# A change to a kernel

A Trainium2 kernel in raw Bass. Each change is traced through the code before it is run; then its result is given, and at the end why.

## The inputs

From the reference program:

~~~python
D_MODEL = 1024
BATCH = 1
SEQ = 256
DEPTH = 1
DEC_BATCH = 8
DEC_SEQ = 4
PAST_LEN = 2048
PAGE_SIZE = 128
DN_HEADS = 4
DN_DK = 128
DN_DV = 128
DN_KEY = DN_HEADS * DN_DK
DN_VAL = DN_HEADS * DN_DV
DN_CONV = 4
DN_CONV_DIM = 2 * DN_KEY + DN_VAL
DN_CHUNK = 64
SSM_INNER = D_MODEL
SSM_HEADDIM = 64
SSM_HEADS = SSM_INNER // SSM_HEADDIM
SSM_GROUPS = 2
SSM_STATE = 128
SSM_CONV = 4
SSM_CONV_DIM = SSM_INNER + 2 * SSM_GROUPS * SSM_STATE
SSM_CHUNK = 64
MOE_GROUPS = 4
MOE_PER_GROUP = 8
MOE_EXPERTS = MOE_GROUPS * MOE_PER_GROUP
MOE_TOPK = 2
MOE_FF = D_MODEL // 4
EPS = 1e-6
IN_SIZES = (DN_CONV_DIM, DN_VAL, DN_HEADS, DN_HEADS,
            SSM_CONV_DIM, SSM_INNER, SSM_HEADS,
            D_MODEL, D_MODEL)
D_IN_PROJ = sum(IN_SIZES)
kernel_name = 'hybrid_gdn_ssd_hmoe_adaln_step'
~~~

The reference program's inputs, by name, type and shape:

~~~text
x_prompt: float32 [1, 256, 1024]
x_sample: float32 [8, 4, 1024]
c_prompt: float32 [1, 1024]
c_sample: float32 [8, 1024]
state_dn_conv: float32 [1, 8, 3, 1536]
state_dn_rec: float32 [1, 8, 4, 128, 128]
state_ssm_conv: float32 [1, 8, 3, 1536]
state_ssm_rec: float32 [1, 8, 16, 64, 128]
w_ada: float32 [1, 1024, 6144]
b_ada: float32 [1, 6144]
norm_mix_w: float32 [1, 1024]
w_in: float32 [1, 1024, 6680]
dn_conv_w: float32 [1, 4, 1536]
dn_A_log: float32 [1, 4]
dn_dt_bias: float32 [1, 4]
dn_norm_w: float32 [1, 128]
w_dn_out: float32 [1, 512, 1024]
ssm_conv_w: float32 [1, 4, 1536]
ssm_conv_b: float32 [1, 1536]
ssm_A_log: float32 [1, 16]
ssm_dt_bias: float32 [1, 16]
ssm_D: float32 [1, 16]
ssm_norm_w: float32 [1, 1024]
w_ssm_out: float32 [1, 1024, 1024]
w_out: float32 [1, 1024, 1024]
norm_ffn_w: float32 [1, 1024]
w_group_router: float32 [1, 1024, 4]
b_group_router: float32 [1, 4]
w_expert_router: float32 [1, 1024, 32]
b_expert_router: float32 [1, 32]
w_exp_gate: float32 [1, 32, 1024, 256]
w_exp_up: float32 [1, 32, 1024, 256]
w_exp_down: float32 [1, 32, 256, 1024]
w_ada_final: float32 [1024, 2048]
b_ada_final: float32 [2048]
final_norm_w: float32 [1024]
~~~

## The kernel

This version passes the check below. Parts that the changes do not touch are left out, as marked.

~~~python
from contextlib import ExitStack
import concourse.bass as bass
from concourse import mybir
F32 = mybir.dt.float32
I32 = mybir.dt.int32
ALU = mybir.AluOpType
ACT = mybir.ActivationFunctionType
AX = mybir.AxisListType
P = 128
D = 1024
KT = D // P
SEQ = 256
NB, NT = 8, 4
SMP = NB * NT
TOK = SEQ + SMP
# ... lines 16 to 18 left out
NC = 1 + NB
CPAD = 32
DH = 4
SH = 16
HD = 64
NG = DH + SH
QKV = 1536
NQ = QKV // P
NU = 2 * NQ
# ... lines 28 to 32 left out
ADA_N = 512
# ... lines 34 to 41 left out
ST = SLOTS // P
ESLOT = 4
ETURN = 2 * ESLOT
EXW = 3 * D * FF // P
# ... lines 46 to 54 left out
def hybrid_step(nc, T, O):
    ctx = ExitStack()
    with ctx:
        def sb(name, shape, dt=F32):
            return ctx.enter_context(nc.sbuf_tensor(name, shape, dt))
        sems = {}
        def S(name):
            if name not in sems:
                sems[name] = ctx.enter_context(nc.semaphore(name))
            return sems[name]
        ident = sb("ident", [P, P])
        ones = sb("ones", [P, P])
        tri = sb("tri", [P, P])
        neg = sb("neg", [P, P])
        tri_s = sb("tri_s", [SMP, SMP])
# ... lines 70 to 75 stand in the diff
        xT = sb("xT", [P, KT, TOK])
        modT = sb("modT", [P, 64, NC])
        colA = sb("colA", [P, A_ROWS])
        colB = sb("colB", [P, B_ROWS])
        scl = sb("scl", [P, KT, NC])
        gsm = sb("gsm", [P, 3, 24])
# ... lines 82 to 84 left out
        wsm = sb("wsm", [P, KT, 24])
        c_new = sb("c_new", [P, NU, 27])
        MIX = 28970
        NA = MIX + (NU + ZT) * TOK
        arena = sb("arena", [P, NA])
        def carve(at, *shape, parts=P):
            n = 1
            for d in shape:
                n *= d
            assert at + n <= NA, (at, shape)
            ap = arena[0:parts, at:at + n]
            if len(shape) == 2:
                ap = ap.rearrange("p (a b) -> p a b", b=shape[1])
            if len(shape) == 3:
                ap = ap.rearrange("p (a b c) -> p a b c", b=shape[1], c=shape[2])
            return ap, at + n
        CO, at = carve(MIX, NU, TOK)
        ZC, at = carve(at, ZT, TOK)
        at = 0
        ada_ring, w_ring = [], []
        for _ in range(2):
            v, at = carve(at, KT, ADA_N)
            ada_ring.append(v)
        for _ in range(2):
            v, at = carve(at, KT, WN)
            w_ring.append(v)
        cst, _ = carve(KT * ADA_N, NU, P, parts=27)
        U, at = carve(at, NU, ROW)
        cv_at = at
        cv, at = carve(at, NQ, CROW)
        dn_halo, q = carve(cv_at, QKV, parts=NB * HALO)
        ssm_halo, q = carve(q, QKV, parts=NB * HALO)
        tabA, q = carve(q, P, parts=A_ROWS)
        tabB, q = carve(q, P, parts=B_ROWS)
        c_tok, _ = carve(at, D, parts=NC)
        HN, at = carve(at, KT, TOK)
        sq, _ = carve(at, KT, TOK)
        x_tok, at = carve(at, 3, D)
# ... lines 123 to 128 stand in the diff
        YI, _ = carve(at, 2, 512)
        EB, at = carve(at, 8, P)
        Qd, at = carve(at, DH, P)
        CBd, _ = carve(at, 8, P)
        Lt, at = carve(at, DH, P)
        Mk, at = carve(at, DH, P)
        CE, _ = carve(at, 8, P)
        CE_s, _ = carve(at, NB, SMP)
        Y, at = carve(at, DH, P)
        Yt, at = carve(at, DH, P)
        Wt, at = carve(at, DH, P)
        kTok, at = carve(at, DH, P)
        vTok, at = carve(at, DH, P)
        Yt_c, Y_c, Mk_c, L_c = (m[:, :, c:c + HF] for m in (Yt, Mk) for c in (0, HF))
        R, at = carve(at, DH, P)
        xdt, at = carve(at, 8, HD)
        xw, at = carve(at, 8, HD)
# ... lines 146 to 156 stand in the diff
        Km, at = carve(at, NB, DH, SMP)
        q = at - NB * DH * SMP - 2 * DH * P - 2 * NB * P - P
        CBd2, q = carve(q, 8, P)
        CE2, q = carve(q, 8, P)
        Rs, _ = carve(at - NB * DH * SMP, DH, P)
        o_s, _ = carve(at - NB * DH * SMP, DH, SMP)
        Sd, at = carve(at, DH, P)
        hT, at = carve(at, SH, HD)
        w_dn, at = carve(0, DH, D)
        w_so, at = carve(at, KT, D)
        w_o, at = carve(at + 2 * 8 * P, KT, D)
        merged, at = carve(at, KT, TOK)
        mtmp, at = carve(at, 2, TOK)
        assert at <= MIX
        at = 0
# ... lines 172 to 177 left out
        H2, at = carve(at, KT, TOK)
        XsT, at = carve(2 * EXW, KT, SLOTS)
        ys_at = at
        YsT, at = carve(at, KT, SLOTS)
        tok_at = at
        h2_tok, at = carve(at, 3, D)
        Pm, at = carve(at, 3, SLOTS)
        iota, at = carve(at, SLOTS)
# ... lines 186 to 201 left out
        Ys, _ = carve(2 * EXW, ST, D)
# ... lines 203 to 207 left out
        y_fin, _ = carve(ys_at, KT, TOK)
        o_tok, _ = carve(0, 3, D)
# ... lines 210 to 215 left out
        bias_row = sb("bias_row", [P, NG])
        alog_row = sb("alog_row", [P, NG])
        dcol = sb("dcol", [SH, NC])
        sp = sb("sp", [P, 3, NG])
        t1 = sb("t1", [P, 3, NG])
        t2 = sb("t2", [P, 3, NG])
        G = sb("G", [P, 3, NG])
        csum = sb("csum", [P, 3, NG])
        ecs = sb("ecs", [P, 3, NG])
        dte = sb("dte", [P, 3, NG])
# ... lines 226 to 231 left out
        ps = ctx.enter_context(nc.psum_tensor("ps", [P, 8, 512], F32))
        def heads(i, n, cols, parts=P, width=P):
            k = -(-n * width // 512)
            v = ps[0:parts, i:i + k, :].rearrange("p a (h c) -> p (a h) c", c=width)
            return v[:, 0:n, 0:cols]
# ... lines 237 to 299 left out
        def tail_pe(e):
            mm, tr = nc.tensor.matmul, nc.tensor.transpose
# ... lines 302 to 380 left out
            with e.Fori(0, E // ETURN) as i:
                bounds = [e.value_load(tab[0:1, 0, bass.ds(i * ETURN, 1)], min_val=0, max_val=5 * E - 1)]
                for s in range(ETURN):
# ... lines 384 to 387 left out
                    with e.Fori(bounds[s], bounds[s + 1]) as c:
# ... lines 389 to 396 left out
                        tr(ps[:, 1, 0:P], h_row[:], ident[:, :]).then_inc(S("h_mm"), 1)
# ... lines 398 to 441 left out
        def tail_act(e, inverse_root, prompt_modulated):
# ... lines 443 to 450 left out
            for t, (o, p) in enumerate(TILES):
                for half in range(2):
                    e.wait_ge(S("h2t_mm"), 2 * t + half + 1)
                    act(h2_tok[0:p, t, half * 512:(half + 1) * 512], ps[0:p, 2 + 2 * t + half if t < 2 else 6 + half, :],
                        ACT.Copy).then_inc(S("h2_tok"), 1)
# ... lines 456 to 458 left out
            for k in range(KT):
                e.wait_ge(S("xs_mm"), k + 1)
                b = 4 + 2 * (k % 2)
                act(XsT[:, k, 0:PAIRS], ps[:, b:b + 2, :].rearrange("p a n -> p (a n)")[:, 0:PAIRS], ACT.Copy).then_inc(S("xs"), 1)
# ... lines 463 to 466 left out
            def result_copied(n):
                e.wait_ge(S("yrow_mm"), n + 1)
                e.wait_ge(S("ys_w"), n + 1)
                act(y_col.rearrange("p m n -> p (m n)"), ps[:, 3, :], ACT.Copy).then_inc(S("y_col"), 1)
            with e.Fori(0, E // ETURN) as i:
                first = e.value_load(tab[0:1, 0, bass.ds(i * ETURN, 1)], min_val=0, max_val=5 * E - 1)
                for s in range(ETURN):
                    end, slot = expert_end(e, i, s)
                    with e.Fori(first, end) as c:
                        off = window(e, c, first, slot)
                        e.wait_ge(S("gu_mm"), c + 1)
                        act(xwin, XsT[:, :, bass.ds(off, CW)], ACT.Copy).then_inc(S("xwin"), 1)
# ... lines 479 to 482 left out
                        act(hact[:].rearrange("p f n -> p (f n)"), ps[:, 1, 0:P], ACT.Copy).then_inc(S("hact"), 1)
# ... lines 484 to 487 left out
            for s in range(ST):
                w = min(P, PAIRS - s * P)
                for half in range(2):
                    i = 2 * s + half
                    e.wait_ge(S("ys_mm"), i + 1)
                    act(Ys[0:w, s, half * 512:(half + 1) * 512], ps[0:w, 4 + i % 4, :], ACT.Copy).then_inc(S("ys"), 1)
# ... lines 494 to 499 left out
            for t, (o, p) in enumerate(TILES):
                for half in range(2):
                    i = 2 * t + half
                    e.wait_ge(S("ot_mm"), i + 1)
                    act(o_tok[0:p, t, half * 512:(half + 1) * 512], ps[0:p, 2 + i, :], ACT.Copy).then_inc(S("o_tok"), 1)
        def tail_dve(e, link, norm_scale, modulated, samples_modulated):
            v = nc.vector
            tt, ts, stt = v.tensor_tensor, v.tensor_scalar, v.scalar_tensor_tensor
            for m in range(KT):
# ... lines 509 to 514 left out
                tt(merged[:, m, :], mtmp[:, 0, :], mtmp[:, 1, :], ALU.add).then_inc(S("merged"), 1)
            def gated_add(m, src, gate, sem):
# ... lines 517 to 522 left out
                tt(xT[:, m, SEQ:TOK], xT[:, m, SEQ:TOK], mtmp[:, 0, 0:SMP], ALU.add).then_inc(S(sem), 1)
# ... lines 524 to 618 left out
        def _(e):
            def load(dst, src, s):
                e.dma_start(dst, src).then_inc(S(s), 16)
            stores = [0]
            def store(dst, src):
                e.dma_start(dst, src).then_inc(S("stored"), 16)
# ... lines 625 to 678 left out
            for h in range(DH):
                load(Sin[:, h], T["state_dn_rec"][0, :, h].rearrange("b k v -> k b v"), "sin_ld")
            hs_in = T["state_ssm_rec"][0].rearrange("b h p n -> (h p) b n")
            hs_out = O["ssm_rec_s"][0].rearrange("b h p n -> (h p) b n")
            e.wait_ge(S("cstate"), NU // 4)
            for name, c0 in (("dn_conv", 0), ("ssm_conv", NQ)):
                store(O[name + "_p"][0, 0], cst[0:3, c0:c0 + NQ, :].rearrange("p a b -> p (a b)"))
                store(O[name + "_s"][0].rearrange("b t c -> (b t) c"),
# ... lines 687 to 705 stand in the diff
            store(O["dn_rec_p"][0, 0].rearrange("h k v -> k h v"), Sd)
            e.wait_ge(S("ht_out"), 2)
            store(O["ssm_rec_p"][0, 0].rearrange("(j a) p n -> (a p) j n", a=2), hT_out)
            tail_loads(e, load, store)
            e.wait_ge(S("stored"), 16 * stores[0])
        @block.gpsimd
        def _(e):
            n = [0]
            def link(ins):
                n[0] += 1
                ins.then_inc(S("pool_chain"), 1)
                e.wait_ge(S("pool_chain"), n[0])
            g = nc.gpsimd
            tail_pool_early(e, link)
            def select(ap, pattern, base, mult, op=ALU.is_ge, fill=0.0):
                link(g.affine_select(out=ap, in_=ap, pattern=pattern, base=base, channel_multiplier=mult,
                                     compare_op=op, fill=fill))
# ... lines 723 to 730 left out
            select(tri[:], [[1, P]], 0, -1)
            link(g.memset(neg[:], 0.0))
            select(neg[:], [[1, P]], 0, -1, fill=NEG)
            for m, start, fill in ((tri_s, 1.0, 0.0), (neg_s, 0.0, NEG)):
                link(g.memset(m[:], start))
                select(m[:], [[1, SMP]], 0, -1, fill=fill)
                select(m[:].rearrange("p (b t) -> p b t", t=NT), [[-NT, NB], [0, NT]], 0, 1, fill=fill)
            link(g.memset(same_s[:], 1.0))
            select(same_s[:].rearrange("p (b t) -> p b t", t=NT), [[-NT, NB], [0, NT]], 0, 1)
            select(same_s[:].rearrange("p (b t) -> p b t", t=NT), [[NT, NB], [0, NT]], NT - 1, -1)
# ... lines 741 to 746 stand in the diff
                odd = level[:, l, :].rearrange("p (n c s) -> p n c s", c=2, s=s)[:, :, 1, :]
                link(g.memset(odd, 1.0))
                select(odd, [[-2 * s, P // (2 * s)], [0, s]], 0, 1)
                select(odd, [[2 * s, P // (2 * s)], [0, s]], s - 1, -1)
# ... lines 751 to 753 left out
            g.affine_select(out=hv, in_=hv, pattern=[[-2, KT], [-1, 2], [0, HD]], base=0, channel_multiplier=1,
# ... lines 755 to 757 left out
            for b in range(NB):
                c0 = SROW + b * STEP + NT
# ... lines 760 to 765 left out
            for b in range(NB):
                c0 = SEQ + b * NT
                link(g.tensor_copy(out=Km[:, b, :, b * NT:(b + 1) * NT], in_=CO[:, DH:2 * DH, c0:c0 + NT]))
# ... lines 769 to 794 stand in the diff
                l = tr(ps[:, 1, k * NC:(k + 1) * NC], c_tok[:, k * P:(k + 1) * P], ident[0:NC, 0:NC])
            l.then_inc(S("first_mm"), 1)
            e.wait_ge(S("tab_ld"), 16 * 10)
            tr(ps[:, 0, 0:A_ROWS], tabA, ident[0:A_ROWS, 0:A_ROWS])
            tr(ps[:, 0, 128:128 + B_ROWS], tabB, ident[0:B_ROWS, 0:B_ROWS]).then_inc(S("first_mm"), 1)
# ... lines 800 to 805 left out
            def ada_transposed(slot, bank):
                tr(ps[:, bank, P:2 * P], mod_rows[:, slot, :], ident[:, :]).then_inc(S("mod_mm"), 1)
# ... lines 808 to 831 left out
            for i, halo in enumerate((dn_halo, ssm_halo)):
                for m in range(NQ):
                    l = tr(ps[:, 2 + i, m * 24:(m + 1) * 24], halo[:, m * P:(m + 1) * P], ident[0:24, 0:24])
                l.then_inc(S("halo_mm"), 1)
            e.wait_ge(S("hn"), 1)
            e.wait_ge(S("x_mod"), KT)
# ... lines 838 to 844 stand in the diff
            def project(i, first):
                for sl in range(2):
# ... lines 847 to 849 left out
                    for m in range(2):
                        for k in range(KT):
                            l = mm(ps[:, 2 + 2 * sl + m, 0:TOK], w_ring[sl][:, k, m * P:(m + 1) * P], HN[:, k, :],
# ... lines 853 to 865 left out
            for m in range(2 * DH):
                if m >= 2:
                    e.wait_ge(S("qk_ln"), m - 1)
                mm(ps[:, m % 2, 0:TOK], ones[:, :], sq[:, m, :], start=True, stop=True).then_inc(S("qk_mm"), 1)
            e.wait_ge(S("consts"), 2)
# ... lines 871 to 879 stand in the diff
            for j in range(KT):
                l = mm(ps[:, 7, 16 + j * NC:16 + (j + 1) * NC], head_rows[:, j, :], dcol[:], start=True, stop=True)
# ... lines 882 to 900 left out
            def ssd_front(n, t, g):
                (o, p), (bc, bb, cb, cs, bx, by, bh, bm) = TILES[t], (SSD_S if t == 2 else SSD_P)[0]
                U_ = tri if p == P else tri_s
                B_, C_ = CO[:, 20 + g, o:o + p], CO[:, 22 + g, o:o + p]
                for h in range(8):
                    l = mm(heads(cs, 8, p)[:, h], G[0:p, t, DH + 8 * g + h:DH + 8 * g + h + 1].broadcast_to([p, P]), U_[0:p, 0:p],
# ... lines 907 to 917 stand in the diff
                    for b in range(NB):
# ... lines 919 to 925 stand in the diff
                e.wait_ge(S("s_ready"), 2 * n + g + 1)
                if t == 2:
                    e.wait_ge(S("hst"), 8 * (g + 1))
                for j in range(4):
                    for a in range(2):
                        h = 2 * j + a
                        out = heads(by, 4, p)[HD * a:HD * (a + 1), j]
                        l = mm(out, xdt[0:p, h, :], CBd_[0:p, h, 0:p], start=True, stop=(t != 1))
                        if t == 1:
                            l = mm(out, hT[:, 8 * g + h, :], CE_[:, h, :], start=False, stop=True)
                if t == 2:
# ... lines 937 to 941 left out
                    for c in range(2):
                        for j in range(4):
                            l = tr(ps[:, 6 + c, j * P:(j + 1) * P], YI[:, c, j * P:(j + 1) * P], ident[:, :])
                l.then_inc(S("y_mm"), 1)
                if t != 2:
                    mm(ps[:, bh, :], Bt[0:p, :], xw[0:p, :, :].rearrange("p a b -> p (a b)"), start=True, stop=True).then_inc(S("dh_mm"), 1)
                else:
                    e.wait_ge(S("bm"), g + 1)
# ... lines 950 to 960 stand in the diff
                e.wait_ge(S("o_sq"), n + 1)
                mm(heads(bank, DH, p), ones[:, :], sqm[:, :, 0:p], start=True, stop=True).then_inc(S("o_ms"), 1)
            def ssd_squares(n, t, g):
                p, bm = TILES[t][1], (SSD_S if t == 2 else SSD_P)[0][7][g]
                e.wait_ge(S("y_sq"), 2 * n + g + 1)
                for j in range(4):
                    l = mm(ps[:, bm, 0:p], ones[:, :], sqm[:, j, 0:p], start=(j == 0), stop=(j == 3))
                l.then_inc(S("y_ms"), 1)
            lv, mk = [0], [0]
            for n, t in enumerate(ORDER):
# ... lines 971 to 977 left out
                for h in range(DH):
                    l = mm(heads(0, DH, p)[:, h], G[0:p, t, h:h + 1].broadcast_to([p, P]), U_[0:p, 0:p], start=True, stop=True)
                l.then_inc(S("dn_sums"), 1)
                for h in range(DH):
                    mm(heads(1, DH, p)[:, h], beta[0:p, t, h:h + 1].broadcast_to([p, P]), ident[0:p, 0:p], start=True, stop=True)
                for h in range(DH):
                    k_, q_ = CO[:, DH + h, o:o + p], CO[:, h, o:o + p]
# ... lines 985 to 991 stand in the diff
                    e.wait_ge(S("km"), 1)
                    e.wait_ge(S("sin_ld"), 64)
                    for h in range(DH):
                        for b in range(NB):
                            l = mm(heads(6, DH, P, p)[:, h], Km[:, b, h, :], Sin[:, h, b, :], start=(b == 0), stop=(b == NB - 1))
# ... lines 997 to 1019 left out
                else:
# ... lines 1021 to 1056 left out
                    l.then_inc(S("wy_mm"), 1)
                    ssd_y(n, t, 1)
                    e.wait_ge(S("y_up"), lv[0] + 1)
# ... lines 1060 to 1066 stand in the diff
                bo, bs, bm = DN_S if t == 2 else DN_P
                e.wait_ge(S("vnew"), n + 1)
                for h in range(DH):
                    out = heads(bo, DH, p)[:, h]
                    l = mm(out, vnew[0:p, h, :], Qd[0:p, h, 0:p], start=True, stop=(t != 1))
                    if t == 1:
                        l = mm(out, Sd[:, h, :], qe[:, h, :], start=False, stop=True)
                if t == 2:
# ... lines 1075 to 1080 left out
                    for c in range(2):
                        for h in range(DH):
                            l = tr(ps[:, 6 + c, h * P:(h + 1) * P], YI[:, c, h * P:(h + 1) * P], ident[:, :])
                l.then_inc(S("o_mm"), 1)
                if t != 2:
                    for h in range(DH):
                        l = mm(heads(bs, DH, P)[:, h], kd[0:p, h, :], vnew[0:p, h, :], start=True, stop=True)
                    l.then_inc(S("ds_mm"), 1)
# ... lines 1089 to 1099 stand in the diff
                if t != 2:
                    o_squares(n, t, bm)
                if t == 2:
                    for g in range(2):
                        e.wait_ge(S("o_out"), n + 1)
                        if g:
                            e.wait_ge(S("y_out"), 1)
                            e.wait_ge(S("hs_new"), 4)
                        else:
                            e.wait_ge(S("sin_new"), DH)
# ... lines 1110 to 1120 left out
        def _(e):
            act = nc.scalar.activation
            n_ = [0]
            def link(ins):
                n_[0] += 1
                ins.then_inc(S("act_chain"), 1)
                e.wait_ge(S("act_chain"), n_[0])
            e.wait_ge(S("c_ld"), 32)
            act(c_tok, c_tok, ACT.Silu).then_inc(S("c_silu"), 1)
            for k in range(KT):
                e.wait_ge(S("x_mm"), k + 1)
                act(xT[:, k, :], ps[:, k % 4 + 2, 0:TOK], ACT.Copy).then_inc(S("xT"), 1)
# ... lines 1133 to 1152 left out
            def evac(i, kind, blk=True):
                for m in range(4):
                    if m == 2 and blk:
                        e.wait_ge(S("ada_mm"), i + 4)
                        act(mod_rows[:, 0, :], ps[:, 6, 0:P], ACT.Copy).then_inc(S("mod_row"), 1)
                    e.wait_ge(S("proj_mm"), i * 4 + (m + 1))
                    src = ps[:, 2 + m, 0:TOK]
                    if kind[0] == "u":
# ... lines 1161 to 1163 left out
                        act(dst[:, SROW:ROW].rearrange("p (b t) -> p b t", t=STEP)[:, :, HALO:STEP],
                            src[:, SEQ:TOK].rearrange("p (b t) -> p b t", t=NT), ACT.Copy).then_inc(S("proj_read"), 1)
# ... lines 1166 to 1168 left out
            def mod_evac(i):
                e.wait_ge(S("mod_mm"), i + 4)
                act(modT[:, bass.ds(i * 4 + 12, 4), :], ps[:, 6, P:2 * P].rearrange("p (m c) -> p m c", c=CPAD)[:, :, 0:NC],
                    ACT.Copy).then_inc(S("mod_read"), 1)
# ... lines 1173 to 1194 left out
            e.wait_ge(S("co"), NQ)
            act(sq, CO[:, 0:2 * DH, :], ACT.Square).then_inc(S("qk_sq"), 1)
# ... lines 1197 to 1210 left out
            act(EL2[:].rearrange("p a b -> p (a b)"), ps[:, 1, 0:NG * NB], ACT.Exp).then_inc(S("sums"), 1)
# ... lines 1212 to 1215 left out
            for i in range(NU // 4):
                e.wait_ge(S("cstate_mm"), i + 1)
                act(cst[:, 4 * i:4 * i + 4, :].rearrange("p a b -> p (a b)"), ps[0:27, i % 2, :], ACT.Copy).then_inc(S("cstate"), 1)
# ... lines 1219 to 1226 left out
            def ssd_decays(n, t, g):
# ... lines 1228 to 1230 left out
                if t == 2:
                    for b in range(NB):
                        e.wait_ge(S("hst_mm"), 8 * g + b + 1)
                        act(HsT[:, b, :], ps[:, 5 + b % 2, :], ACT.Copy).then_inc(S("hst"), 1)
                    e.wait_ge(S("inter_mm"), g + 2)
                    act(YI, ps[:, 6:8, :], ACT.Copy).then_inc(S("inter"), 1)
# ... lines 1237 to 1246 left out
            for n, t in enumerate(ORDER):
# ... lines 1248 to 1256 left out
                if t == 2:
                    act(Yt[0:p, :, 0:p], heads(0, DH, p, p), ACT.Copy).then_inc(S("yt"), 1)
                    e.wait_ge(S("w_mm"), 1)
                    act(Wt[0:p, :, 0:p], heads(1, DH, p, p), ACT.Copy).then_inc(S("w"), 1)
                    lv += 1
                else:
                    act(Yt_c, heads(0, DH, HF, P, HF), ACT.Copy).then_inc(S("yt"), 1)
                    for l in range(1, 7):
                        e.wait_ge(S("w_mm"), lv + 1)
                        r = slice(0 if l < 6 else HF, P)
                        act(Wt[r, :, 0:HF], ps[r, 1, 0:DH * HF].rearrange("p (h c) -> p h c", c=HF), ACT.Copy).then_inc(S("w"), 1)
# ... lines 1268 to 1274 left out
                            ssd_norm(n, t, 0)
                            ssd_bounds(n, t, 1)
# ... lines 1277 to 1283 stand in the diff
                bo, bs, bm = DN_S if t == 2 else DN_P
                if t == 2:
                    e.wait_ge(S("inter_mm"), 1)
                    act(YI, ps[:, 6:8, :], ACT.Copy).then_inc(S("inter"), 1)
# ... lines 1288 to 1302 left out
            for i in range(2):
                e.wait_ge(S("ht_mm"), i + 1)
                act(hT_out[:, 4 * i:4 * i + 4, :].rearrange("p a b -> p (a b)"), ps[:, 2 + i, :], ACT.Copy).then_inc(S("ht_out"), 1)
            tail_act(e, inverse_root, prompt_modulated)
        @block.vector
        def _(e):
            v = nc.vector
            tt, ts, stt = v.tensor_tensor, v.tensor_scalar, v.scalar_tensor_tensor
            n_ = [0]
            def link(ins):
                n_[0] += 1
                ins.then_inc(S("dve_chain"), 1)
                e.wait_ge(S("dve_chain"), n_[0])
# ... lines 1316 to 1348 left out
            modulated(HN)
            samples_modulated(HN, SHIFT1, 1)
            e.nop().then_inc(S("hn"), 1)
            for i in range(2):
                e.wait_ge(S("halo_mm"), i + 1)
                for b in range(NB):
                    l = v.tensor_copy(U[:, NQ * i:NQ * (i + 1), SROW + b * STEP:SROW + b * STEP + HALO],
                                      ps[:, 2 + i, 0:NQ * 24].rearrange("p (m r) -> p m r", r=24)[:, :, 3 * b:3 * b + 3])
                l.then_inc(S("halo_read"), 1)
# ... lines 1358 to 1365 stand in the diff
            tt(t1[:], t1[:], a, ALU.max).then_inc(S("gsm_arg"), 1)
            e.wait_ge(S("gsm_f"), 1)
            link(ts(t2[:], t1[:], 1.0, None, ALU.add))
            link(ts(sp[:], t2[:], -1.0, 1e-30, ALU.add, ALU.add))
            link(v.reciprocal(sp[:], sp[:]))
            link(tt(sp[:], sp[:], t1[:], ALU.mult))
# ... lines 1372 to 1383 left out
            tt(GM[:], G[0:SMP, 2, :].unsqueeze(2).broadcast_to([SMP, NG, NB]),
               seq_of[:].unsqueeze(1).broadcast_to([SMP, NG, NB]), ALU.mult).then_inc(S("gates"), 1)
            for first, conv in ((0, colA[:, A_CONV:A_CONV + 48]), (NQ, colB[:, B_CONV:B_CONV + 48])):
                for m in range(NQ):
# ... lines 1388 to 1393 left out
                    for i in range(1, 4):
                        l = stt(acc, u[:, i:i + CROW], conv[:, NQ * i + m:NQ * i + m + 1], acc, ALU.mult, ALU.add)
# ... lines 1396 to 1399 left out
            stt(CO[:, 0:DH, :], sq[:, 0:DH, :], P ** -0.5, CO[:, 0:DH, :], ALU.mult, ALU.mult)
            link(tt(CO[:, DH:2 * DH, :], sq[:, DH:2 * DH, :], CO[:, DH:2 * DH, :], ALU.mult))
            e.nop().then_inc(S("qk_normed"), 1)
            e.wait_ge(S("sums_mm"), 1)
# ... lines 1404 to 1413 stand in the diff
            link(v.tensor_copy(drep[:].rearrange("p a b -> p (a b)"), ps[:, 7, 16:16 + KT * NC]))
            e.nop().then_inc(S("drep"), 1)
# ... lines 1416 to 1421 left out
            def ssd_front(n, t, g):
                p, (bc, bb, cb, cs, bx, by, bh, bm) = TILES[t][1], (SSD_S if t == 2 else SSD_P)[0]
                ng = neg if p == P else neg_s
                hs = slice(DH + 8 * g, DH + 8 * g + 8)
# ... lines 1426 to 1428 left out
                for h in range(8):
                    c = DH + 8 * g + h
# ... lines 1431 to 1439 stand in the diff
                l = tt(CBd_[0:p, :, 0:p], D2[0:p, :, 0:p], ps[0:p, bc:bc + 1, 0:p].broadcast_to([p, 8, p]), ALU.mult)
                if t == 1:
                    l = tt(CE_[:, :, 0:p], EB[:, :, 0:p], CO[:, 22 + g:23 + g, o:o + p].broadcast_to([P, 8, p]), ALU.mult)
                if t == 2:
                    l = tt(CE_s.rearrange("p b (h t) -> p h b t", t=NT), EB[:, :, 0:p].rearrange("p h (b t) -> p h b t", t=NT),
                           CO[:, 22 + g, o:o + p].rearrange("p (b t) -> p b t", t=NT).unsqueeze(1).broadcast_to([P, 8, NB, NT]),
                           ALU.mult)
                l.then_inc(S("s_ready"), 1)
            def ssd_y(n, t, g):
                (o, p), ((bc, bb, cb, cs, bx, by, bh, bm), (CBd_, CE_, R_)) = TILES[t], SSD_S if t == 2 else SSD_P
                hs = slice(DH + 8 * g, DH + 8 * g + 8)
# ... lines 1451 to 1455 left out
                if t == 2:
                    for a in range(2):
                        half = slice(HD * a, HD * (a + 1))
                        for j in range(4):
                            r = R_[half, j, 0:p].rearrange("p (c b t) -> p c b t", c=2, t=NT)
                            inter = ps[half, 6:8, j * P:(j + 1) * P].rearrange("p c (b h t) -> p c b h t", h=8, t=NT)
                            l = tt(r, r, inter[:, :, :, 2 * j + a, :], ALU.add)
                    link(l)
# ... lines 1464 to 1472 stand in the diff
                    dh = heads(bh, 8, HD, P, HD)
                    if t == 0:
                        v.tensor_copy(hg, dh).then_inc(S("ht"), 1)
                    else:
                        link(tt(hg, hg, elast[:, t, hs].unsqueeze(2).broadcast_to([P, 8, HD]), ALU.mult))
                        tt(hg, hg, dh, ALU.add).then_inc(S("ht"), 1)
            def ssd_out(n, t, g):
                (o, p), R_ = TILES[t], (SSD_S if t == 2 else SSD_P)[1][2]
                e.wait_ge(S("y_root"), 2 * n + g + 1)
                for j in range(4):
                    c = B_SNORM + 4 * g + j
                    l = stt(CO[:, NQ + 4 * g + j, o:o + p], R_[:, j, 0:p], colB[:, c:c + 1], rs[:, 0, 0:p], ALU.mult, ALU.mult)
                l.then_inc(S("y_out"), 1)
            lv = [0]
            for n, t in enumerate(ORDER):
                o, p = TILES[t]
                ng = neg if p == P else neg_s
                e.wait_ge(S("dn_eb"), n + 1)
                for h in range(DH):
# ... lines 1492 to 1501 stand in the diff
                tt(Qd[0:p, :, 0:p], heads(3, DH, p, p), dec, ALU.mult)
                lo, hi = slice(0, HF), slice(HF, P)
                if t == 2:
                    def lev(l):
                        return level[0:p, l:l + 1, 0:p].broadcast_to([p, DH, p])
                    link(tt(Lt[0:p, :, 0:p], heads(1, DH, p, p), Lt[0:p, :, 0:p], ALU.mult))
                    link(tt(Y[0:p, :, 0:p], Lt[0:p, :, 0:p], lev(0), ALU.mult))
                    tt(Mk[0:p, :, 0:p], Lt[0:p, :, 0:p], lev(1), ALU.mult).then_inc(S("mk"), 1)
                    link(tt(Y[0:p, :, 0:p], ident[0:p, 0:p].unsqueeze(1).broadcast_to([p, DH, p]), Y[0:p, :, 0:p], ALU.subtract))
# ... lines 1511 to 1537 left out
                for l_ in range(1, 7 if t != 2 else 2):
# ... lines 1539 to 1545 left out
                    if t == 2:
                        tt(Y[0:p, :, 0:p], Y[0:p, :, 0:p], heads(2, DH, p, p), ALU.subtract).then_inc(S("y_up"), 1)
# ... lines 1548 to 1552 left out
                    else:
                        ts(Y[lo, :, hi], heads(2, DH, HF, P, HF)[lo], -1.0, None, ALU.mult).then_inc(S("y_up"), 1)
# ... lines 1555 to 1571 left out
                if t == 2:
                    e.wait_ge(S("inter_mm"), 1)
                    for h in range(DH):
                        tt(Sin[:, h], Sin[:, h], EL2[:, h, :].unsqueeze(2).broadcast_to([P, NB, P]), ALU.mult)
                    e.wait_ge(S("o_mm"), 1)
                    link(v.tensor_copy(out=o_s, in_=heads(bo, DH, SMP)))
                    for b in range(NB):
                        at_ = slice(b * NT, (b + 1) * NT)
                        inter = ps[:, 6 + b // 4, :].rearrange("p (h b t) -> p h b t", h=DH, b=4)[:, :, b % 4, at_]
                        l = tt(o_s[:, :, at_], o_s[:, :, at_], inter, ALU.add)
# ... lines 1582 to 1589 stand in the diff
                    if t == 0:
                        l = v.tensor_copy(Sd, heads(bs, DH, P))
                    else:
                        for h in range(DH):
                            l = stt(Sd[:, h, :], Sd[:, h, :], elast[:, t, h:h + 1], heads(bs, DH, P)[:, h], ALU.mult, ALU.add)
                    l.then_inc(S("sd_new"), 1)
                e.wait_ge(S("o_root"), n + 1)
                on = CO[:, 0:DH, o:o + p]
# ... lines 1598 to 1630 left out
~~~

## The check

Each version is built for the chip and then run in the instruction-level simulator with its race detector on. The run must end, and the outputs must be finite and agree with the reference within bounds. A version can fail by a data race, a semaphore race, a deadlock, NaN or inf, wrong values, a read of memory that it has not written, or a refusal by the build. The simulator fills memory that was never written with NaN and refuses most reads of bytes that still belong to an earlier tile.

## Change 1, to the kernel above

~~~diff
--- before.py
+++ after.py
@@ -70,6 +70,8 @@
         neg_s = sb("neg_s", [SMP, SMP])
         same_s = sb("same_s", [SMP, SMP])
         seq_of = sb("seq_of", [SMP, NB])
+        quad = sb("quad", [P, 4, 2])
+        pair = sb("pair", [P, 2])
         level = sb("level", [P, 7, P])
         head_rows = sb("head_rows", [SH, KT, P])
         eps_c = sb("eps_c", [P, 1])
@@ -123,6 +125,7 @@
         at = 0
         Sin, at = carve(at, DH, NB, P)
         Hs, at = carve(at, 4, NB, P)
+        Hs_g = (Hs, carve(0, 4, NB, P)[0])
         HsT, at = carve(at, NB, 4 * P)
         hT_out, _ = carve(at, KT, P)
         D2, at = carve(at, 8, P)
@@ -146,11 +149,9 @@
         vnew, at = carve(at, DH, P)
         kd, at = carve(at, DH, P)
         qe, at = carve(at, DH, P)
-        Bm, _ = carve(at, NB, P, parts=SMP)
-        Vm = []
-        for _ in range(2):
-            v, at = carve(at, NB, P, parts=SMP)
-            Vm.append(v)
+        Vm, at = carve(at, DH, 2, P)
+        Bm, _ = carve(at, 2, P)
+        at += NB * P
         Bt, at = carve(at, P)
         rs, at = carve(at, DH, P)
         sqm, at = carve(at, DH, P)
@@ -687,19 +688,19 @@
                       cst[3:27, c0:c0 + NQ, :].rearrange("p a b -> p (a b)"))
             e.wait_ge(S("stored"), 64)
             for j in range(4):
-                load(Hs[:, j], hs_in[j * P:(j + 1) * P], "hs_ld")
+                load(Hs_g[0][:, j], hs_in[j * P:(j + 1) * P], "hs_ld")
             for h in range(DH):
                 e.wait_ge(S("sin_new"), h + 1)
                 store(O["dn_rec_s"][0, :, h].rearrange("b k v -> k b v"), Sin[:, h])
+            e.wait_ge(S("stored"), 16 * stores[0])
+            e.wait_ge(S("hs_ld"), 64)
+            for j in range(4):
+                load(Hs_g[1][:, j], hs_in[(4 + j) * P:(5 + j) * P], "hs_ld")
             for g in range(2):
                 for j in range(4):
                     e.wait_ge(S("hs_new"), 4 * g + j + 1)
-                    e.dma_start(hs_out[(4 * g + j) * P:(4 * g + j + 1) * P], Hs[:, j]).then_inc(S("hs_stored"), 16)
-                e.wait_ge(S("hs_stored"), 64 * (g + 1))
-                if g == 0:
-                    for j in range(4):
-                        load(Hs[:, j], hs_in[(4 + j) * P:(5 + j) * P], "hs_ld")
-            e.wait_ge(S("stored"), 16 * stores[0])
+                    e.dma_start(hs_out[(4 * g + j) * P:(4 * g + j + 1) * P], Hs_g[g][:, j]).then_inc(S("hs_stored"), 16)
+            e.wait_ge(S("hs_stored"), 128)
             load(w_dn, T["w_dn_out"][0].rearrange("(k p) n -> p k n", p=P), "wout_ld")
             load(w_so, T["w_ssm_out"][0].rearrange("(k p) n -> p k n", p=P), "wout_ld")
             e.wait_ge(S("sd_new"), 2)
@@ -741,6 +742,12 @@
             link(g.memset(seq_of[:], 1.0))
             select(seq_of[:], [[-NT, NB]], 0, 1)
             select(seq_of[:], [[NT, NB]], NT - 1, -1)
+            link(g.memset(quad[:], 1.0))
+            select(quad[:], [[-40, 4], [-NT, 2]], 0, 1)
+            select(quad[:], [[40, 4], [NT, 2]], NT - 1, -1)
+            link(g.tensor_tensor(out=pair[:], in0=quad[:, 0, :], in1=quad[:, 1, :], op=ALU.add))
+            for i in range(2, 4):
+                link(g.tensor_tensor(out=pair[:], in0=pair[:], in1=quad[:, i, :], op=ALU.add))
             link(g.memset(level[:], 0.0))
             for l in range(7):
                 s = 1 << l
@@ -769,26 +776,31 @@
             e.nop().then_inc(S("km"), 1)
             e.wait_ge(S("vnew"), 1)
             for h in range(DH):
-                if h >= 2:
-                    e.wait_ge(S("sin_mm"), h - 1)
-                link(g.tensor_tensor(out=Vm[h % 2], in0=vnew[0:SMP, h:h + 1, :].broadcast_to([SMP, NB, P]),
-                                     in1=seq_of[:].unsqueeze(2).broadcast_to([SMP, NB, P]), op=ALU.mult))
+                link(g.tensor_tensor(out=Vm[:, h], in0=vnew[:, h:h + 1, :].broadcast_to([P, 2, P]),
+                                     in1=pair[:].unsqueeze(2).broadcast_to([P, 2, P]), op=ALU.mult))
                 e.nop().then_inc(S("vm"), 1)
             for h in range(2):
                 e.wait_ge(S("bt"), h + 1)
-                e.wait_ge(S("sin_mm"), DH)
-                link(g.tensor_tensor(out=Bm, in0=Bt[0:SMP, :].unsqueeze(1).broadcast_to([SMP, NB, P]),
-                                     in1=seq_of[:].unsqueeze(2).broadcast_to([SMP, NB, P]), op=ALU.mult))
+                if h:
+                    e.wait_ge(S("hs_mm"), 4)
+                link(g.tensor_tensor(out=Bm, in0=Bt.unsqueeze(1).broadcast_to([P, 2, P]),
+                                     in1=pair[:].unsqueeze(2).broadcast_to([P, 2, P]), op=ALU.mult))
                 e.nop().then_inc(S("bm"), 1)
                 e.wait_ge(S("hst_mm"), 8 * (h + 1))
                 for j in range(4):
-                    link(g.tensor_tensor(out=Hs[:, j], in0=Hs[:, j],
+                    link(g.tensor_tensor(out=Hs_g[h][:, j], in0=Hs_g[h][:, j],
                                          in1=drep[:, 4 * h + j, 0:NB].unsqueeze(2).broadcast_to([P, NB, P]), op=ALU.mult))
                     e.nop().then_inc(S("hs_decayed"), 1)
             tail_pool(e, link)
         @block.tensor
         def _(e):
             mm, tr = nc.tensor.matmul, nc.tensor.transpose
+            def four(t, out, cols, rhs, start=True, stop=True):
+                if t < 2:
+                    return mm(out, cols, rhs, start=start, stop=stop)
+                for i in range(4):
+                    l = mm(out[SMP * i:SMP * (i + 1)], cols, rhs, start=start, stop=stop)
+                return l
             e.wait_ge(S("consts"), 1)
             e.wait_ge(S("c_silu"), 1)
             for k in range(KT):
@@ -838,7 +850,7 @@
             e.wait_ge(S("small_ld"), 16 * 8)
             for t, (o, p) in enumerate(TILES):
                 for k in range(KT):
-                    l = mm(ps[0:p, 1, t * 24:(t + 1) * 24], HN[:, k, o:o + p], wsm[:, k, :], start=(k == 0), stop=(k == KT - 1))
+                    l = four(t, ps[:, 1, t * 24:(t + 1) * 24], HN[:, k, o:o + p], wsm[:, k, :], start=(k == 0), stop=(k == KT - 1))
             l.then_inc(S("gsm_mm"), 1)
             e.wait_ge(S("halo_read"), 2)
             e.wait_ge(S("mod_read"), 4)
@@ -871,9 +883,8 @@
             e.wait_ge(S("gates"), 2)
             e.wait_ge(S("qk_ln"), 2 * DH)
             for t, (o, p) in enumerate(TILES):
-                mm(ps[0:p, 0, t * NG:(t + 1) * NG], (tri if p == P else tri_s)[0:p, 0:p], G[0:p, t, :], start=True, stop=True)
-                mm(ps[0:p, 0, 64 + t * NG:64 + (t + 1) * NG], (ones if p == P else same_s)[0:p, 0:p], G[0:p, t, :],
-                   start=True, stop=True)
+                four(t, ps[:, 0, t * NG:(t + 1) * NG], (tri if p == P else tri_s)[:], G[0:p, t, :])
+                four(t, ps[:, 0, 64 + t * NG:64 + (t + 1) * NG], (ones if p == P else same_s)[:], G[0:p, t, :])
             mm(ps[:, 1, 0:NG * NB], ones[0:SMP, :], GM[:].rearrange("p a b -> p (a b)"), start=True, stop=True)
             mm(ps[0:SH, 7, 0:NB], G[0:SMP, 2, DH:NG], seq_of[:], start=True, stop=True).then_inc(S("sums_mm"), 1)
             e.wait_ge(S("dcol"), 1)
@@ -907,11 +918,15 @@
                            start=True, stop=True)
                 l.then_inc(S("s_sums"), 1)
                 mm(ps[0:p, bc, 0:p], B_, C_, start=True, stop=True)
-                tr(ps[0:p, bb, cb:cb + P], B_, ident[:, :])
+                if t < 2:
+                    tr(ps[:, bb, cb:cb + P], B_, ident[:, :])
+                else:
+                    four(t, ps[:, bb, cb:cb + P], B_, ident[:, :])
                 if t != 2 and g:
                     e.wait_ge(S("ht"), 2 * t + 1)
                 for j in range(4):
-                    l = tr(heads(bx, 4, P, p)[:, j], CO[:, NQ + 4 * g + j, o:o + p], ident[:, :])
+                    x_ = CO[:, NQ + 4 * g + j, o:o + p]
+                    l = tr(heads(bx, 4, P)[:, j], x_, ident[:, :]) if t < 2 else four(t, heads(bx, 4, P)[:, j], x_, ident[:, :])
                 l.then_inc(S("s_mm"), 1)
                 if t == 2:
                     e.wait_ge(S("hs_ld"), 64 * (g + 1))
@@ -919,7 +934,7 @@
                         if b >= 2:
                             e.wait_ge(S("hst"), 8 * g + b - 1)
                         for j in range(4):
-                            l = tr(ps[:, 5 + b % 2, j * P:(j + 1) * P], Hs[:, j, b, :], ident[:, :])
+                            l = tr(ps[:, 5 + b % 2, j * P:(j + 1) * P], Hs_g[g][:, j, b, :], ident[:, :])
                         l.then_inc(S("hst_mm"), 1)
             def ssd_y(n, t, g):
                 p, ((bc, bb, cb, cs, bx, by, bh, bm), (CBd_, CE_, R_)) = TILES[t][1], SSD_S if t == 2 else SSD_P
@@ -950,11 +965,13 @@
                     for j in range(4):
                         if j == 2:
                             ssd_squares(n, t, g)
-                        if j >= 2:
-                            e.wait_ge(S("hs_new"), 4 * g + j - 1)
-                        for c in range(2):
-                            l = mm(ps[:, 1 + 2 * (j % 2) + c, :], xw[0:p, 2 * j:2 * j + 2, :].rearrange("p a b -> p (a b)"),
-                                   Bm[:, 4 * c:4 * c + 4, :].rearrange("p b v -> p (b v)"), start=True, stop=True)
+                        if j == 2:
+                            e.wait_ge(S("hs_new"), 4 * g + 2)
+                        for i in range(4):
+                            r = slice(SMP * i, SMP * (i + 1))
+                            l = mm(ps[:, 1 + i, 2 * P * (j % 2):2 * P * (j % 2 + 1)],
+                                   xw[r, 2 * j:2 * j + 2, :].rearrange("p a b -> p (a b)"),
+                                   Bm[r].rearrange("p b v -> p (b v)"), start=True, stop=True)
                         l.then_inc(S("hs_mm"), 1)
             def o_squares(n, t, bank):
                 p = TILES[t][1]
@@ -985,7 +1002,10 @@
                     mm(heads(2, DH, p, p)[:, h], k_, k_, start=True, stop=True)
                     mm(heads(3, DH, p, p)[:, h], k_, q_, start=True, stop=True)
                 for h in range(DH):
-                    tr(heads(4, DH, P, p)[:, h], CO[:, DH + h, o:o + p], ident[:, :])
+                    if t < 2:
+                        tr(heads(4, DH, P)[:, h], CO[:, DH + h, o:o + p], ident[:, :])
+                    else:
+                        four(t, heads(4, DH, P)[:, h], CO[:, DH + h, o:o + p], ident[:, :])
                     l = tr(heads(5, DH, P, p)[:, h], CO[:, 2 * DH + h, o:o + p], ident[:, :])
                 l.then_inc(S("dn_mm"), 1)
                 if t == 2:
@@ -1060,7 +1080,7 @@
                     lv[0] += 1
                 e.wait_ge(S("r"), n + 1)
                 for h in range(DH):
-                    l = mm(heads(0, DH, P, p)[:, h], Y[0:p, h, 0:p], R[0:p, h, :], start=True, stop=True)
+                    l = four(t, heads(0, DH, P)[:, h], Y[0:p, h, 0:p], R[0:p, h, :])
                 l.then_inc(S("vnew_mm"), 1)
                 if t != 2:
                     ssd_squares(n, t, 1)
@@ -1089,11 +1109,12 @@
                 else:
                     for h in range(DH):
                         e.wait_ge(S("vm"), h + 1)
-                        if h >= 2:
-                            e.wait_ge(S("sin_new"), h - 1)
-                        for c in range(2):
-                            l = mm(ps[:, 2 * (h % 2) + c, :], kd[0:p, h, :],
-                                   Vm[h % 2][:, 4 * c:4 * c + 4, :].rearrange("p b v -> p (b v)"), start=True, stop=True)
+                        if h == 2:
+                            e.wait_ge(S("sin_new"), 2)
+                        for i in range(4):
+                            r = slice(SMP * i, SMP * (i + 1))
+                            l = mm(ps[:, i, 2 * P * (h % 2):2 * P * (h % 2 + 1)], kd[r, h, :],
+                                   Vm[r, h].rearrange("p b v -> p (b v)"), start=True, stop=True)
                         l.then_inc(S("sin_mm"), 1)
                         if h == 1:
                             o_squares(n, t, bm)
@@ -1277,7 +1298,7 @@
                         if l == 5:
                             ssd_decays(n, t, 1)
                 e.wait_ge(S("vnew_mm"), n + 1)
-                act(vnew[0:p], heads(0, DH, P, p), ACT.Copy).then_inc(S("vnew"), 1)
+                act(vnew, heads(0, DH, P), ACT.Copy).then_inc(S("vnew"), 1)
                 if t != 2:
                     ssd_norm(n, t, 1)
                     e.wait_ge(S("y_out"), 2 * n + 2)
@@ -1358,8 +1379,8 @@
             e.wait_ge(S("gsm_mm"), 1)
             e.wait_ge(S("consts"), 1)
             for t, (o, p) in enumerate(TILES):
-                v.tensor_copy(gsm[0:p, t, NG:24], ps[0:p, 1, t * 24 + NG:t * 24 + 24])
-                l = tt(gsm[0:p, t, 0:NG], ps[0:p, 1, t * 24:t * 24 + NG], bias_row[0:p, :], ALU.add)
+                v.tensor_copy(gsm[:, t, NG:24], ps[:, 1, t * 24 + NG:t * 24 + 24])
+                l = tt(gsm[:, t, 0:NG], ps[:, 1, t * 24:t * 24 + NG], bias_row[:], ALU.add)
             link(l)
             a = gsm[:, :, 0:NG]
             link(ts(t1[:], a, -1.0, None, ALU.mult))
@@ -1404,10 +1425,10 @@
             link(v.memset(csum[:], 0.0))
             link(v.memset(dte[:], 0.0))
             for t, (o, p) in enumerate(TILES):
-                l = v.tensor_copy(csum[0:p, t, :], ps[0:p, 0, t * NG:(t + 1) * NG])
+                l = v.tensor_copy(csum[:, t, :], ps[:, 0, t * NG:(t + 1) * NG])
             link(l)
             for t, (o, p) in enumerate(TILES):
-                l = tt(dte[0:p, t, :], ps[0:p, 0, 64 + t * NG:64 + (t + 1) * NG], csum[0:p, t, :], ALU.subtract)
+                l = tt(dte[:, t, :], ps[:, 0, 64 + t * NG:64 + (t + 1) * NG], csum[:, t, :], ALU.subtract)
             link(l)
             e.nop().then_inc(S("dte_arg"), 1)
             e.wait_ge(S("drep_mm"), 1)
@@ -1431,9 +1452,9 @@
                     l = stt(D2[0:p, h, 0:p], heads(cs, 8, p, p)[:, h], csum[0:p, t, c:c + 1], ng[0:p, 0:p], ALU.subtract, ALU.add)
                 l.then_inc(S("s_arg"), 1)
                 e.wait_ge(S("s_mm"), 2 * n + g + 1)
-                v.tensor_copy(Bt[0:p, :], ps[0:p, bb, cb:cb + P]).then_inc(S("bt"), 1)
-                link(tt(xdt[0:p], heads(bx, 8, HD, p, HD), sp[0:p, t, hs].unsqueeze(2).broadcast_to([p, 8, HD]), ALU.mult))
-                tt(xw[0:p], xdt[0:p], dte[0:p, t, hs].unsqueeze(2).broadcast_to([p, 8, HD]), ALU.mult)
+                v.tensor_copy(Bt, ps[:, bb, cb:cb + P]).then_inc(S("bt"), 1)
+                link(tt(xdt, heads(bx, 8, HD, P, HD), sp[:, t, hs].unsqueeze(2).broadcast_to([P, 8, HD]), ALU.mult))
+                tt(xw, xdt, dte[:, t, hs].unsqueeze(2).broadcast_to([P, 8, HD]), ALU.mult)
             def ssd_decays(n, t, g):
                 (o, p), ((bc, bb, cb, cs, bx, by, bh, bm), (CBd_, CE_, R_)) = TILES[t], SSD_S if t == 2 else SSD_P
                 e.wait_ge(S("s_exp"), 2 * n + g + 1)
@@ -1464,9 +1485,10 @@
                 tt(R_[:, :, 0:p], R_[:, :, 0:p], ZC[:, 4 + 4 * g:8 + 4 * g, o:o + p], ALU.mult).then_inc(S("y1"), 1)
                 if t == 2:
                     for j in range(4):
-                        e.wait_ge(S("hs_mm"), 4 * g + j + 1)
+                        e.wait_ge(S("hs_mm"), 4 * g + j + 2 - j % 2)
                         e.wait_ge(S("hs_decayed"), 4 * g + j + 1)
-                        tt(Hs[:, j], Hs[:, j], heads(1 + 2 * (j % 2), NB, P), ALU.add).then_inc(S("hs_new"), 1)
+                        hs_ = Hs_g[g][:, j].rearrange("p (i b) n -> p i (b n)", i=4)
+                        tt(hs_, hs_, ps[:, 1:5, 2 * P * (j % 2):2 * P * (j % 2 + 1)], ALU.add).then_inc(S("hs_new"), 1)
                 else:
                     e.wait_ge(S("dh_mm"), 2 * t + g + 1)
                     hg = hT[:, 8 * g:8 * g + 8, :]
@@ -1492,10 +1514,10 @@
                     l = stt(D2[0:p, h, 0:p], heads(0, DH, p, p)[:, h], csum[0:p, t, h:h + 1], ng[0:p, 0:p], ALU.subtract, ALU.add)
                 l.then_inc(S("dn_arg"), 1)
                 e.wait_ge(S("dn_mm"), n + 1)
-                v.tensor_copy(kTok[0:p], heads(4, DH, P, p))
+                v.tensor_copy(kTok, heads(4, DH, P))
                 link(v.tensor_copy(vTok[0:p], heads(5, DH, P, p)))
                 for h in range(DH):
-                    ts(kd[0:p, h, :], kTok[0:p, h, :], dte[0:p, t, h:h + 1], None, ALU.mult)
+                    ts(kd[:, h, :], kTok[:, h, :], dte[:, t, h:h + 1], None, ALU.mult)
                 e.wait_ge(S("dn_exp"), n + 1)
                 dec = D2[0:p, 0:DH, 0:p]
                 link(tt(Lt[0:p, :, 0:p], heads(2, DH, p, p), dec, ALU.mult))
@@ -1582,8 +1604,9 @@
                     link(l)
                     e.nop().then_inc(S("o_sum"), 1)
                     for h in range(DH):
-                        e.wait_ge(S("sin_mm"), h + 1)
-                        tt(Sin[:, h], Sin[:, h], heads(2 * (h % 2), NB, P), ALU.add).then_inc(S("sin_new"), 1)
+                        e.wait_ge(S("sin_mm"), h + 2 - h % 2)
+                        sin_ = Sin[:, h].rearrange("p (i b) v -> p i (b v)", i=4)
+                        tt(sin_, sin_, ps[:, 0:4, 2 * P * (h % 2):2 * P * (h % 2 + 1)], ALU.add).then_inc(S("sin_new"), 1)
                 else:
                     e.wait_ge(S("ds_mm"), t + 1)
                     e.wait_ge(S("o_mm"), n + 1)
~~~

### Trace

**Step 1. The diff, hunk by hunk.**
- SBUF: `quad` [P,4,2] and `pair` [P,2] are added.
- `Hs_g` pairs `Hs` with a view at arena offset 0.
- `Vm` becomes one [DH,2,P] carve, `Bm` a separate [2,P] carve, then `at += NB * P`.
- Sync queue: half 1 of the SSM state loads into `Hs_g[1]` after the `stored` and `hs_ld` waits. The mid `hs_stored` wait goes.
- Pool builds `pair`. `Vm` and `Bm` are masked with it on 128 partitions, and waits on `sin_mm` are replaced or removed.
- PE: `four` repeats a sample result in four 32-partition groups (gates, sums, B, x, k, v_new).
- The state-update matmuls use row groups 32i, into banks 1+i (`hs_mm`) or i (`sin_mm`).
- ACT copies all of `vnew`.
- DVE handles `gsm`, `csum`, `dte`, `Bt`, `xdt`, `xw`, `kTok` and `kd` on 128 partitions. The state adds read four banks and wait on pairs of heads.

**Step 2. Arena layout.** `Vm` takes 4·2·128 = 1024 elements. `Bm` takes 256 inside the next 1024, which `at += NB * P` reserves. The old pair of `Vm` slots took 2048 as well, so Bt, rs, sqm and Km keep their offsets. The expression `at - NB*DH*SMP - 2*DH*P - 2*NB*P - P` subtracts 1024+1024+2048+128 and lands on `Vm`. Thus `CBd2` covers `Vm` and `CE2` covers `Bm`. Could either be written while `Bm` is live? The SSD_S/SSD_P assignment is left out. If the prompt owns them, DVE writes them after sample `ssd_y`, whose `hs_mm` wait reaches 8, and `Bm` is dead. The old `Bm` lay under `CBd2`, so the exposure is no wider.

**Step 3. Hs_g[1] over Sin.** `Sin` starts at 0 and holds 4·8·128 = 4096 elements; `Hs_g[1]` is exactly those bytes. Can a load land under a live reader? Each Sin store waits `sin_new >= h+1`, and then `e.wait_ge(S("stored"), 16 * stores[0])` covers every Sin store. PE's reads of Sin precede `inter_mm`, on which DVE waits before its multiply and therefore before `sin_new`. The loads come after all of these. `w_dn` at 0 and `w_so` at 4096 load only after `hs_stored >= 128`, that is 8 DMAs of 16, so both halves have been read out.

**Step 4. hs_ld values and deadlock.** Four loads give 64, `wait_ge(hs_ld, 64)` follows, and four more give 128. PE waits for 64, then 128, so no second-half increment can fill the first wait. Does Sync block something PE needs? Its wait needs sin_new 4, and PE's g=0 path needs that too. Half 1's load no longer needs `hs_new`. No cycle appears.

**Step 5. The mask.** The first select keeps p − 40i − 4c ≥ 0, the second keeps −p + 40i + 4c + 3 ≥ 0, so ones stand at p in [40i+4c, 40i+4c+3]. Group i holds sample rows at 32i + 4b + t, and b = 2i+c gives 40i+4c+t. At i=0: 0..3 and 4..7. At i=2: 80..83 and 84..87. At i=3: 120..123 and 124..127. The sum over i is the right selector. Every Pool instruction passes through `link`, so the Trainium skill's warning in "GPSIMD Engine Reference" about different cores is met; `pair` is read only by Pool.

**Step 6. Are rows 32..127 all written?** For t=2, `gsm` comes from `four` in bank 1, accumulating over k. Four quadrants are open at once, each with start at k=0. The Trainium skill's PSUM page says groups in different quadrants of one bank are independent, so no partial is lost. `bias_row` is [P,NG], already read in full by t=0. `csum` and `dte` sources are `four` outputs in bank 0 with [32,32] stationary operands. `kTok` reads heads(4), 32 rows times four; `Bt` reads bank bb; `xdt` reads bank bx; `vnew` reads bank 0. All have four writers. The matmul against `ident` gives cols.T, [32,128], as the transpose did. The G and exponential lines are left out; the full memsets of `csum` and `dte` are visible, but the range of the exp is not.

**Step 7. DN update banks.** h=0 writes banks 0..3 at columns 0:256, h=1 the same banks at 256:512. The second start clears bits, not data, and neither accumulates further. DVE waits `h + 2 - h % 2`: 2, 2, 4, 4. PE at h=2 waits `sin_new >= 2`, so both reads are over before reuse; h=3 follows on PE. `o_squares` at h=1 needs `o_sq`, which follows `o_sum`, issued before DVE's loop. No cycle. Are banks 2 and 3 touched earlier than before? The old h=1 wrote them with only the `vm` wait too, so only issue time moved. The DN_S banks are left out.

**Step 8. SSD update banks.** j=0 and 1 fill banks 1..4. DVE waits hs_mm 4g+2, 4g+2, 4g+4, 4g+4. PE before j=2 waits hs_new 4g+2. `ssd_squares` needs y_sq, after `y1`, which DVE issues before waiting on hs_mm, and both j=0 and 1 are already issued. g=1 waits hs_new 4 before its front. The following tile's waits are in left-out lines 971 to 977: if they counted banks singly, j=3's wider read would matter. That cannot be settled here.

**Step 9. Row tiles.** The dangerous case is two row tiles writing one bank concurrently. Row group i writes only bank i, or 1+i, in every j or h. Operands start at 32i on both sides, 0/32/64/96, which the TensorE page of the Trainium skill lists as tile positions. Output is 128×256 fp32, 1 KiB within one bank. `four` uses one row group and different column groups, on disjoint partitions.

**Step 10. Values.** Bank i columns c·128+n hold batch 2i+c. `"p (i b) n -> p i (b n)"` with i=4 gives [P,4,256], matching `ps[:, 1:5, ...]`. The kd, vnew and dte replicas agree, so each batch sums its own four rows. DVE has one PSUM input.

**Step 11. Removed waits.** `Vm` has one slot per h, so no sin_mm wait is needed. `Bm` no longer shares with `Vm`. For h=1 it waits `hs_mm >= 4`, after the last g=0 reader. DVE's g=1 `Bt` and `xw` writes wait s_mm, issued after PE saw hs_new 4, hence after `bm` 1 and hs_mm 4. The next `vnew` write follows PE's `vm >= 4`.

**Step 12. Weighing.** No fault follows from the printed lines. The riskiest new access is the load of `Hs_g[1]` over Sin, closed by `e.wait_ge(S("stored"), 16 * stores[0])`. What remains is the hidden waits ahead of the next tile, where a bank race is possible. The forecast is a pass.

Verdict before the run: it passes the check (chance of passing: 82 in 100).

### Result

The version passed the check. It also gave the right result on a Trainium2 chip.

## Why change 1 passed

A near version failed with a data race:

~~~text
PsumBankConflict: PSUM bank conflict (core 0): DVE READ(ps) and the earlier PE WRITE(ps) both use PSUM bank 0, partitions 0-31, and nothing orders them: the earlier instruction is PE instruction #1257 and engine DVE is only synchronized with PE instructions through #1256.
Prior Instruction I-1877 :  PE Matmult wait:S[vm]>=2 out=[dt.float32@ps_set+256:[[4096, 128], [1, 256]]] in=[dt.float32@arena_set+21760:[[43946, 32], [1, 256]], dt.float32@arena_set+20608:[[43946, 32], [1, 128]]] start_tensor_calc=True stop_tensor_calc=True tile_size=(32, 128) tile_position=(0, 0) 
[cut]
~~~

From that version to this one:

~~~diff
--- before.py
+++ after.py
@@ -966,6 +966,6 @@
                         if j == 2:
                             ssd_squares(n, t, g)
-                        if j >= 2:
-                            e.wait_ge(S("hs_new"), 4 * g + j - 1)
+                        if j == 2:
+                            e.wait_ge(S("hs_new"), 4 * g + 2)
                         for i in range(4):
                             r = slice(SMP * i, SMP * (i + 1))
@@ -1110,6 +1110,6 @@
                     for h in range(DH):
                         e.wait_ge(S("vm"), h + 1)
-                        if h >= 2:
-                            e.wait_ge(S("sin_new"), h - 1)
+                        if h == 2:
+                            e.wait_ge(S("sin_new"), 2)
                         for i in range(4):
                             r = slice(SMP * i, SMP * (i + 1))
@@ -1486,5 +1486,5 @@
                 if t == 2:
                     for j in range(4):
-                        e.wait_ge(S("hs_mm"), 4 * g + j + 1)
+                        e.wait_ge(S("hs_mm"), 4 * g + j + 2 - j % 2)
                         e.wait_ge(S("hs_decayed"), 4 * g + j + 1)
                         hs_ = Hs_g[g][:, j].rearrange("p (i b) n -> p i (b n)", i=4)
@@ -1605,5 +1605,5 @@
                     e.nop().then_inc(S("o_sum"), 1)
                     for h in range(DH):
-                        e.wait_ge(S("sin_mm"), h + 1)
+                        e.wait_ge(S("sin_mm"), h + 2 - h % 2)
                         sin_ = Sin[:, h].rearrange("p (i b) v -> p i (b v)", i=4)
                         tt(sin_, sin_, ps[:, 0:4, 2 * P * (h % 2):2 * P * (h % 2 + 1)], ALU.add).then_inc(S("sin_new"), 1)
~~~

The easiest place to break is the state update. Two consecutive heads now share banks: for h=0 and h=1, `ps[:, i, 2 * P * (h % 2):2 * P * (h % 2 + 1)]` writes columns 0:256 and then 256:512 of banks 0 to 3. DVE reading head 0 while PE writes head 1 touches disjoint columns of one bank, and the PSUM page makes the hazard bank × quadrant, whatever the address. `e.wait_ge(S("sin_mm"), h + 2 - h % 2)` gives 2, 2, 4, 4, so DVE starts only after both heads of a pair. `if h == 2: e.wait_ge(S("sin_new"), 2)` keeps PE away until both reads end.

The near version waited `h + 1`. Its message names a PE matmul with `S[vm]>=2` at `ps_set+256`, tile_position (0, 0): head 1, i=0, bank 0. DVE was synchronized only through #1256, likely head 0's last matmul, with the DVE read likely head 0's add. Its PE wait `h - 1` would also have let h=2 start after one add. The `hs_mm` and `hs_new` lines apply the same pairing to banks 1 to 4; no message shows their failure.

The bank rule comes from the skill page and the message, the pairing from the code.

The trace in hindsight. Step 7 decided it, computing 2, 2, 4, 4 and finding `sin_new >= 2` before reuse; step 8 does the same for banks 1 to 4.

Step 5 is false in "Every Pool instruction passes through `link`": `g.affine_select(out=hv, ...` is printed without it. The instructions that build `quad` and `pair` do use it.

Step 9 is false in "`four` uses one row group": with `HN[:, k, o:o + p]`, and for B, x and k, the contraction covers 128 partitions, all four row groups. Only the G sums and `Y`/`R` use 32 rows.

Steps 2, 6, 7 and 8 rested partly on left-out lines: the SSD_S/SSD_P and DN_S banks, the exp, and the next tile's waits. The pass settles those doubts for this version.

To carry over. When matmul outputs of successive iterations are packed into different columns of the same PSUM banks, check that the reader waits for every writer of the bank, and the next writer for every reader, not just for its own columns.
